# A change to a kernel

A Trainium2 kernel in raw Bass. Each change is traced through the code before it is run; then its result is given, and at the end why.

## The inputs

From the reference program:

~~~python
D_MODEL = 2048
BATCH = 1
SEQ = 256
DEPTH = 1
POOL_WINDOWS = (2, 4, 8, 16)
POOL_GROUPS = 4
POOL_WIDTH = D_MODEL // 2
POOL_GROUP_DIM = POOL_WIDTH // POOL_GROUPS
GLA_HEADS = 4
GLA_KEY_DIM = D_MODEL // 2
GLA_VALUE_DIM = D_MODEL
GLA_HEAD_K = GLA_KEY_DIM // GLA_HEADS
GLA_HEAD_V = GLA_VALUE_DIM // GLA_HEADS
GLA_GATE_RANK = 16
GLA_GATE_TAU = 16.0
GLA_CHUNK = 64
D_FF = -(-8 * D_MODEL // (3 * 256)) * 256
N_BRANCHES = 2
EPS = 1e-6
IN_SIZES = (POOL_WIDTH, GLA_KEY_DIM, GLA_KEY_DIM, GLA_VALUE_DIM, GLA_GATE_RANK, GLA_VALUE_DIM, N_BRANCHES * D_MODEL)
D_IN = sum(IN_SIZES)
DEPTH_2 = 2
MEM_TOKENS = 256
ROPE_THETA = 10000.0
Q_BLOCK = 128
MLA_HEADS = D_MODEL // 256
QK_NOPE_DIM = 128
QK_ROPE_DIM = 64
QK_HEAD_DIM = QK_NOPE_DIM + QK_ROPE_DIM
V_HEAD_DIM = 128
Q_LORA_RANK = D_MODEL // 4
KV_LORA_RANK = D_MODEL // 8
MLA_WIDTH = MLA_HEADS * V_HEAD_DIM
CONV_WIDTH = D_MODEL // 4
CONV_K = 3
MEM_HEADS = 4
MEM_HEAD_DIM = D_MODEL // 16
def setup_inputs(seed=0):
    out = dict(first_inputs(seed))
    for name, value in second_inputs(seed + 1).items():
        if name != "x":
            out[name + "_2"] = value
    return out
def setup_inputs(seed=0):
    import zlib
    import numpy as np
    out = dict(_drawn_inputs(seed))
    spreads = {}
    factors = {'b_branch_gates': 8.0,
     'q_norm_g_2': 8.0,
     'kv_norm_g_2': 8.0,
     'mem_norm_g_2': 8.0,
     'post_norm_g_2': 3.627}
    for name, (base, spread) in spreads.items():
        noise = np.random.default_rng([zlib.crc32(name.encode()), seed]).standard_normal(out[name].shape)
        drawn = base * np.exp(spread * noise) if base else spread * noise
        out[name] = __import__('jax').numpy.asarray(drawn.astype(out[name].dtype))
    for name, factor in factors.items():
        out[name] = (out[name] * factor).astype(out[name].dtype)
    return out
~~~

## The kernel

This version passes the check below. Parts that the changes do not touch are left out, as marked.

~~~python
from contextlib import ExitStack
import numpy as np
import concourse.bass as bass
from concourse import mybir
F32 = mybir.dt.float32
F32R = mybir.dt.float32r
I32 = mybir.dt.int32
ACT = mybir.ActivationFunctionType
ALU = mybir.AluOpType
AX = mybir.AxisListType
T = 256
DM = 2048
EPS = 1e-6
NRAW, NSPLIT, AHEAD = 6, 4, 3
LAST, NLAST = "o13", 8
LEVELS = (64, 32, 16, 8, 4, 2, 1)
REACH = 16
POOL = (26, 49)
DECAY = (56, 59, 62, 65)
# ... lines 20 to 26 stand in the diff
C_END = C_INV + 32
GAINS = {}
_at = 0
for _n, _w in (("mix_pre", 16), ("ffn_pre", 16), ("pre0", 16), ("pre1", 16), ("mem0", 16), ("mem1", 16),
# ... lines 31 to 35 left out
PARTS = ((0, 3), (3, 3), (6, 3), (9, 2))
KO = (12, 13, 14, 15, 0, 1, 2, 3, 4, 5, 8, 9, 10, 11, 6, 7)
def shape_constants():
    c = np.zeros((128, C_END), np.float32)
    c[:, C_ID:C_ID + 128] = np.eye(128, dtype=np.float32)
# ... lines 41 to 50 stand in the diff
        c[:, C_MASK + l * 128:C_MASK + (l + 1) * 128] = pair / 16.0
    inv = 1.0 / (np.float32(10000.0) ** (np.arange(0, 64, 2, dtype=np.float32) / np.float32(64)))
    c[:, C_INV:C_INV + 32] = inv.astype(np.float32)
    pm = np.zeros((256, 4, 256), np.float64)
    for g, w in enumerate((2, 4, 8, 16)):
        for t in range(256):
            lo = max(t + 1 - w, 0)
            pm[lo:t + 1, g, t] = 1.0 / (t + 1 - lo)
            pm[t, g, t] -= 1.0
    pm = pm[ORDER][:, :, ORDER]
    pool = pm.astype(np.float32).reshape(2, 128, 1024).transpose(1, 0, 2).reshape(128, 2048)
    return c, np.ascontiguousarray(pool)
class Group:
    def __init__(self, name, act, cols, kts, per=2, gain=None, swap=False, ev=("d", 2)):
        self.name, self.act, self.cols, self.kts, self.per = name, act, cols, list(kts), per
        self.gain, self.swap, self.ev = gain, swap, ev
        self.n = sum(w for _, w in cols)
def weight_groups(a):
    k16 = range(16)
    out = []
    def add(name, act, w, c0, n=512, kts=k16, **more):
        out.append(Group(name, act, [(w[:, c0:c0 + n], n)], kts, **more))
# ... lines 73 to 79 stand in the diff
        add(f"v{h}", "hT", w_in, 3072 + 512 * h, ev=("a", 2))
        add(f"r{h}", "hT", w_in, 5136 + 512 * h, ev=("a", 2))
    for c in range(4):
        add(f"ga{c}", "hT", w_in, 7184 + 512 * c)
        add(f"gb{c}", "hT", w_in, 9232 + 512 * c)
        add(f"ya{c}", "paT", a["w_branch_a"][0], 512 * c, kts=range(8), ev=("d", 1))
        add(f"yb{c}", "oT", a["w_branch_b"][0], 512 * c, ev=("d", 1))
    for c in range(4):
        add(f"wo{c}", "mixT", a["w_out"][0], 512 * c, ev=("a" if c == 3 else "d", 2))
    add("mk0", "memT", a["w_mk_2"][0], 0, gain="mem0", ev=("a", 2))
    add("mv0", "memT", a["w_mv_2"][0], 0, gain="mem0", ev=("a", 2))
    def gate_up(part):
        c0, n = PARTS[part]
# ... lines 93 to 95 left out
    def down(part):
        c0, n = PARTS[part]
# ... lines 98 to 140 left out
class Plan:
    def __init__(self, groups):
        self.groups = groups
        self.g = {g.name: g for g in groups}
        self.first, self.end, self.evac, self.slabs, self.slab_at = {}, {}, {}, [], []
        self.split, self.loaded = [], []
        n, ev, ops, landed = 0, {"a": 0, "d": 0}, 0, [0] * NRAW
        for g in groups:
            self.first[g.name] = n
            at = 0
            while at < len(g.kts):
                kts = g.kts[at:at + (1 if n < 4 else g.per)]
# ... lines 153 to 191 left out
MEM_FROM, MEM_LOADS, MEM_SPLITS = ("d30", "o00"), ((-16, -15, 6, 10), (4, 5, 14, 20)), ((1, 5, 12, 16), (8, 12, 20, 26))
ROUNDS = ((56, 60, 63, 69), (70, 74, 77, 81), (96, 100, 103, 107), (118, 122, 125, 129), (140, 144, 147, 151),
          (158, 162, 165, 169))
# ... lines 195 to 201 stand in the diff
d_cm d_bi0 d_bi1 d_bc d_pos d_m0 d_m1 d_m2 d_m3 d_x d_out""".split() + [f"raw{i}" for i in range(NRAW)]
class Waits:
    def __init__(self, engine):
        self.engine, self.seen = engine, {}
    def wait_ge(self, sem, value):
        if self.seen.get(id(sem), 0) < value:
            self.seen[id(sem)] = value
            self.engine.wait_ge(sem, value)
class Memory:
    pass
def buffers(nc, ctx):
    m = Memory()
    base = 1152
    def at(name, shape, off, dt=F32):
        return nc.alloc_sbuf_tensor_at(name, shape, dt, offset=base + int(off * 1024))
# ... lines 217 to 219 left out
    m.pm = [ctx.enter_context(nc.psum_tensor(f"pm{i}", [128, 2, 512], F32)) for i in range(2)]
    m.pb = {i: ctx.enter_context(nc.psum_tensor(f"pb{i}", [128, 512], F32)) for i in (4, 5, 6, 7)}
    m.ident = at("ident", [128, 128], 0)
    m.gain = at("gain", [128, G_END], 0.5)
# ... lines 224 to 233 left out
    m.xT = at("xT", [128, 16, T], RB + 16)
    m.xsq = at("xsq", [128, 16, T], RC)
    m.xsum = at("xsum", [128, T], 204.5)
    m.warm = at("warm", [128, 512], 180, F32R)
    m.hT = halves("hT", 16, RA, RA + 16)
    m.p_tm = at("p_tm", [128, 2, 1024], RB)
    m.dT = at("dT", [128, 8, T], RB + 16)
    m.poolM = at("poolM", [128, 2, 4, T], RC + 16)
    m.wpool = at("wpool", [128, 8, T], RC + 24)
    m.paT = halves("paT", 8, RC + 32, RC + 40)
# ... lines 244 to 251 stand in the diff
    m.oT = [halves(f"oT{h}", 4, RC + 8 * h, RC + 8 * h + 4) for h in range(4)]
    m.ring = ([at(f"stg{i}", [128, 2, 512], 180 + 4 * i) for i in range(2)]
              + [at(f"g2{i}", [128, 2, 512], 200.5 + 4 * i) for i in range(2)])
    m.TMP = at("TMP", [128, 7, 128], 188)
    m.AT = at("AT", [128, 3, 128], 192)
    m.G = at("G", [128, 3, 2, 128], 193.5)
    m.E = at("E", [128, 8, 2, 2, 128], RB + 16)
# ... lines 259 to 263 left out
    m.msq = at("msq", [128, 16, T], RC + 40)
# ... lines 265 to 301 left out
    m.uT = [at(f"uT{l}", [128, 4, T], 200 + 8 * l) for l in range(2)]
    m.cT = [at(f"cT{l}", [128, 4, T], 204 + 8 * l) for l in range(2)]
# ... lines 304 to 309 left out
    m.neg_half, m.pf, m.ones, m.first = stat(2), stat(2), stat(1), stat(1)
# ... lines 311 to 318 left out
    def gcol(name, i):
        o = GAINS[name][0] + i
        return m.gain[:, o:o + 1]
    m.gcol = gcol
    return m
def strided(t, offset, *dims):
    whole = t[:]
    return bass.AP(whole.tensor, offset, [list(whole.ap[0])] + [list(d) for d in dims])
def key_columns(t, l, m):
    return strided(t, l * 512, (m, 2), (2 * m, 128 // m), (1, m))
def query_columns(t, l, m):
    return strided(t, l * 512 + 256, (m, 2), (2 * m, 128 // m), (1, m))
def woven(t, offset, m):
    return strided(t, offset, (256 + m, 2), (2 * m, 128 // m), (1, m))
def part(c):
    return slice(c * 512, (c + 1) * 512)
def piece(k):
    return next(i for i, (_, end) in enumerate(PIECES) if k < end)
def ready(p, act, k, layer):
    if act in ("hT", "x2T", "xT3"):
        n = {"hT": 0, "x2T": 0, "xT3": 16 * (layer + 1)}[act]
        return ("hT_l" if act == "hT" else "xt_l"), n + k + 1
# ... lines 341 to 352 left out
def sync_program(nc, s, m, a, cst, cpool, out, p):
# ... lines 354 to 356 left out
    def load(j):
        g, kts, _ = p.slabs[j]
        r = m.raw[j % NRAW][:, 0:len(kts) * g.n].rearrange("p (k n) -> p k n", n=g.n)
        o = 0
        for ap, n in g.cols:
            if j >= NRAW:
                w.wait_ge(s["lo"], p.split[j - NRAW])
# ... lines 364 to 369 left out
    def spread(dst, src):
        e.dma_start(dst[:, :], src.broadcast_to([128, DM])).then_inc(s["d_bc"], 16)
    def memory_again(n):
        for c in range(4):
            yield p.first[MEM_FROM[n]] + MEM_LOADS[n][c]
            if n:
                w.wait_ge(s["mm"], p.end["mv1"])
# ... lines 377 to 380 left out
    def background():
        yield 9
        e.dma_start(m.poolM[:, :, :, :].rearrange("p a g t -> p (a g t)"), cpool).then_inc(s["d_pm"], 16)
# ... lines 384 to 390 stand in the diff
        e.dma_start(m.cM[:, :], cst[:, C_M:C_M + 512]).then_inc(s["d_cm"], 16)
        e.dma_start(m.cMask[:, :], cst[:, C_MASK:C_MASK + 896]).then_inc(s["d_cm"], 16)
        b_br = a["b_branch_gates"][0]
        for n in range(8):
            c, br = n // 2, n % 2
            if c == 0:
                yield 76
                w.wait_ge(s["la_d"], 16)
            else:
                yield p.end[f"g{'ab'[br]}{c - 1}"] + 2
                w.wait_ge(s["ev_d"], p.evac[f"g{'ab'[br]}{c - 1}"])
            e.dma_start(m.BI[br][:, :], b_br[br:br + 1, part(c)].broadcast_to([128, 512])).then_inc(s[f"d_bi{br}"], 16)
        yield p.end["ya3"] + 1
        w.wait_ge(s["mm"], p.end["ya3"])
# ... lines 405 to 447 left out
    for half in range(2):
# ... lines 449 to 460 left out
        e.tensor_tensor(m.rs[name], m.var[name], m.neg_half, ALU.pow).then_inc(s["rstd"], 1)
    def last_part(dst, bc, loads):
        w.wait_ge(s["d_bc"], loads)
        for half in range(2):
            e.tensor_tensor(dst[:, half, part(3)], dst[:, half, part(3)], bc[:, part(3)], ALU.mult).then_inc(s["scl"], 1)
    inverse_root("x")
    for h in range(4):
        for half in range(2):
# ... lines 469 to 487 left out
    for half in range(2):
# ... lines 489 to 491 left out
def tensor_program(nc, s, m, p):
    e = nc.tensor
    w = Waits(e)
    pb, ident = m.pb, m.ident
# ... lines 496 to 499 left out
    def turn(b, j, src):
        w.wait_ge(s["d_id"], 16)
        for half in range(2):
            o = j * T + half * 128
            ins = e.transpose(pb[b][:, o:o + 128], src[half], ident[:, :])
        return ins
    def turn_pair(b, src, f0):
        for j in range(2):
            ins = turn(b, j, [src[:, half, (f0 + j) * 128:(f0 + j + 1) * 128] for half in range(2)])
        return ins
    def row_sums(at0, src, sem, value, done, stat):
        yield at0
        free(5)
        w.wait_ge(s["nh"], 2)
        w.wait_ge(s[sem], value)
        for half in range(2):
            ins = e.matmul(pb[5][:, half:half + 1], src[:, half * 128:half * 128 + 128], m.ones, start=True, stop=True)
        ins.then_inc(s[done], 1)
        bank[5] = ("st_v", RS[stat])
    def pool(c):
        for i in range(2):
            ft0 = 4 * c + 2 * i
            yield POOL[c] + i
            free(4 + i)
            w.wait_ge(s["ev_a"], p.evac[f"p{c}"])
            w.wait_ge(s["d_pm"], 16)
# ... lines 526 to 534 stand in the diff
            yield POOL[c] + 4 + i
            w.wait_ge(s["dT"], j + 1)
            w.wait_ge(s["d_wp"], 16)
            for f in range(2):
                for h in range(2):
                    ins = e.matmul(pb[4 + i][:, f * T:(f + 1) * T], m.wpool[:, ft0 + h, f * 128:(f + 1) * 128],
                                   m.dT[:, ft0 + h, :], start=(h == 0), stop=(h == 1))
            ins.then_inc(s["pool_m"], 1)
            bank[4 + i] = ("paT_l", 2 * j + 2)
    def decay():
        for i in range(4):
            half, c = i // 2, i % 2
# ... lines 547 to 555 stand in the diff
        for i in range(2):
            yield (p.end[f"qk{h}"] + 7 if h else QK0) + 2 * i
            free(6 + i)
            w.wait_ge(s["ev_a"], p.evac[f"qk{h}"])
# ... lines 560 to 566 stand in the diff
        V, E, AT = m.HV[h], m.E, m.AT
        at0 = p.end[f"v{h}"]
        yield at0 + 2
        free(4)
        w.wait_ge(s["la_d"], 16)
        w.wait_ge(s["d_cm"], 32)
        for half in range(2):
            for ft in range(2):
                c0, o = h * 256 + ft * 128, half * 256 + ft * 128
                ins = e.matmul(pb[4][:, o:o + 128], m.la[:, half, c0:c0 + 128], m.cM[:, half * 128:half * 128 + 128],
                               start=True, stop=True)
        ins.then_inc(s["sc_m"], 1)
        bank[4] = ("g_c", 2 * h + 1)
        for i in range(2):
# ... lines 581 to 583 left out
            for j in range(4):
                for ft in range(2):
                    ins = e.matmul(pb[4 + i][:, j * 128:j * 128 + 128], E[:, 4 * i + j, 0, ft, :], E[:, 4 * i + j, 1, ft, :],
                                   start=(ft == 0), stop=(ft == 1))
            ins.then_inc(s["lev_m"], 1)
# ... lines 589 to 632 left out
    def lat_turns(l, name, n, at0):
        S = m.S2[S2_OF[name]]
# ... lines 635 to 640 left out
    def attention(l, r, which):
        idx = 2 * (6 * l + r)
        if which == 0:
# ... lines 644 to 646 left out
            if r < 2:
# ... lines 648 to 650 left out
                for ln in range(2):
                    h = 2 * r + ln
                    for qh in range(2):
# ... lines 654 to 656 left out
                        ins = e.matmul(o, m.qmT[1][:, h, qs], m.mkS[0][:, h, :], start=False, stop=True)
                    ins.then_inc(s["sc"], 1)
            else:
# ... lines 660 to 665 left out
                def straight(qh):
                    qs = slice(qh * 128, qh * 128 + 128)
                    for ln in range(2):
# ... lines 669 to 671 left out
                        ins = e.matmul(o, ql_[:, ln, qs], kh_[:, ln, :], start=False, stop=(qh == 1))
# ... lines 673 to 685 left out
        if which == 1:
            for ln in range(2):
                free(6 + ln)
                w.wait_ge(s["ex"], 2 * (idx + ln) + 2)
                for kk in range(2):
                    ins = turn(6 + ln, kk, [m.P[ln][:, qh, kk * 128:kk * 128 + 128] for qh in range(2)])
                ins.then_inc(s["pt_t"], 1)
                bank[6 + ln] = ("pt_c", idx + ln + 1)
        if which == 2:
            for ln in range(2):
                h = 2 * r + ln if r < 2 else 2 * (r - 2) + ln
                w.wait_ge(s["pt_c"], idx + ln + 1)
                for qh in range(2):
                    for kk in range(2):
                        v = m.mv[l][:, kk, h * 128:h * 128 + 128] if r < 2 else m.vt[:, kk, h, :]
                        ins = e.matmul(pb[4 + ln][:, qh * 128:qh * 128 + 128], m.PT[ln][:, kk, qh * 128:qh * 128 + 128], v,
# ... lines 702 to 710 left out
    def uq_turn(l, j):
        S = m.S2[S2_OF[f"uq{j}"]]
        free(6)
        w.wait_ge(s["ev_a"], p.evac[f"uq{l}{j}"])
        for f in range(2):
            ins = turn(6, f, [S[:, half, f * 192:f * 192 + 128] for half in range(2)])
# ... lines 717 to 810 left out
    for i, g in enumerate(p.groups):
        acc = m.pm[i % 2]
# ... lines 813 to 815 left out
        for k in g.kts:
# ... lines 817 to 820 left out
            if k == g.kts[0] and i >= 2:
                before = p.groups[i - 2]
                w.wait_ge(s[f"ev_{before.ev[0]}"], p.evac[before.name])
            if n:
                w.wait_ge(s["lo"], p.split[j])
            if n == 0:
                w.wait_ge(s["hi"], p.split[j])
                w.wait_ge(s["hT_h"], 1)
# ... lines 829 to 833 left out
            if g.act in ("memA", "memB"):
                (ah, al), kk = (m.memA if g.act == "memA" else m.memB)[k // 8], k % 8
            else:
                ah, al = m.oT[k // 4] if g.act == "oT" else m.acts[g.act]
                kk = k % 4 if g.act == "oT" else k
            at0 = (n - p.slabs[j][2]) * g.n
# ... lines 840 to 849 stand in the diff
                    for half in range(2):
                        ins = e.matmul(acc[:, half, :], x[:, 0, half * 128:half * 128 + 128], y[:, c], start=(sem == "hi"),
                                       stop=False)
            else:
                for half in range(1 if g.name == LAST else 2):
                    t = slice(half * 128, half * 128 + 128)
                    o = acc[:, half, 0:g.n]
                    e.matmul(o, ah[:, kk, t], h[:, c], start=first, stop=False)
                    e.matmul(o, ah[:, kk, t], l[:, c], start=False, stop=False)
                    ins = e.matmul(o, al[:, kk, t], h[:, c], start=False, stop=last)
            if g.name != LAST:
                ins.then_inc(s["mm"], 1)
            elif last:
                ins.then_inc(s["half"], 1)
# ... lines 864 to 867 left out
    acc = m.pm[p.groups.index(g) % 2]
# ... lines 869 to 871 left out
        (ah, al), (h, l) = m.acts[g.act], (m.wh[p.slot[j]], m.wl[p.slot[j]])
# ... lines 873 to 875 left out
def scalar_program(nc, s, m, xT, gains, p):
    e = nc.scalar
    w = Waits(e)
    sq = [0]
# ... lines 880 to 899 left out
    def taken(i, name, dst, func=ACT.Copy, scale=None, n=512):
        acc = m.pm[p.groups.index(p.g[name]) % 2]
        w.wait_ge(s["mm"], p.end[name])
        for half in range(2):
            e.activation(dst[:, half, 0:n], acc[:, half, 0:n], func, scale=m.rs[scale][:, half:half + 1]
                         ).then_inc(s["ev_a"], 1)
    def out_squares(name, key, c):
        acc = m.pm[p.groups.index(p.g[name]) % 2]
        w.wait_ge(s["mm"], p.end[name])
        for half in range(2):
            squares(acc[:, half, :], m.ssq[key][:, half * 4 + c:half * 4 + c + 1])
    def out_last(name, dst):
        acc = m.pm[p.groups.index(p.g[name]) % 2]
        for half in range(2):
            e.activation(dst[:, half, part(3)], acc[:, half, :], ACT.Copy).then_inc(s["ev_a"], 1)
    def attention(l, r, which):
        idx = 2 * (6 * l + r)
        if which == 0:
            for ln in range(2):
                nb, ls = m.lane[ln][1], m.lane[ln][2]
# ... lines 920 to 933 left out
    def uq_taken(l, j):
        key = f"uq{j}"
        before = {"uq0": ("kv_t", l + 1), "uq1": ("qm_t", 2 * l + 2), "uq2": ("uq_t", 4 * l + 2),
# ... lines 937 to 952 left out
    def ukv_taken(l, j):
        name = f"ukv{l}{j}"
        acc = m.pm[p.groups.index(p.g[name]) % 2]
        S = m.S2[S2_OF[f"ukv{j}"]]
# ... lines 957 to 964 left out
        for half in range(2):
# ... lines 966 to 1000 left out
        for half in range(2):
            squares(m.X[:, half, part(c)], m.ssq[f"r{r}"][:, half * 4 + c:half * 4 + c + 1])
    def layer(l):
# ... lines 1004 to 1026 left out
        for half in range(2):
# ... lines 1028 to 1035 left out
        for half in range(2):
# ... lines 1037 to 1132 left out
        else:
            acc = m.pm[p.groups.index(p.g[LAST]) % 2]
            w.wait_ge(s["half"], 1)
            squares(acc[:, 0, :], m.ssq["lay1"][:, 3:4])
            w.wait_ge(s["mm"], p.end[LAST])
            squares(acc[:, 1, :], m.ssq["lay1"][:, 7:8])
    def background():
        w.wait_ge(s["d_g0"], 16)
        for k in range(16):
            yield k - 1 if k < 2 else k // 2
            w.wait_ge(s[f"d_t{piece(k)}"], 16)
            e.activation(m.hT[0][:, k, :], m.xT[:, k, :], ACT.Copy, scale=m.gcol("mix_pre", k)).then_inc(s["hT_h"], 1)
        for c in range(4):
            yield 9 + c
            e.activation(m.xsq[:, 4 * c:4 * c + 4, :], m.xT[:, 4 * c:4 * c + 4, :], ACT.Square).then_inc(s["xsq"], 1)
        def pooled(c):
            for i in range(2):
                yield POOL[c] + 5 + i
                w.wait_ge(s["pool_m"], 4 * c + 2 + i + 1)
                high_gain(4 + i, m.paT[0], 4 * c + 2 * i, "pool", 4 * c + 2 * i, "paT_h")
        yield POOL[0] - 3
        w.wait_ge(s["rstd"], RS["x"])
        taken(0, "p0", m.p_tm[:, :, part(0)], scale="x")
# ... lines 1156 to 1164 stand in the diff
            w.wait_ge(s["la_d"], 3 * i + 3)
            e.activation(m.latmp[:, i, :], m.latmp[:, i, :], ACT.Exp, scale=-1.0).then_inc(s["la_a"], 1)
        for h in range(4):
            yield p.end[f"qk{h}"] if h else QK0 - 4
            if h >= 2:
                w.wait_ge(s["qk_t"], 2 * h - 2)
                w.wait_ge(s["dg"], 2 * h - 2)
            taken(0, f"qk{h}", m.ring[h % 2], scale="x")
            if h == 0:
                yield DECAY[3] + 4
                for i in range(4):
                    w.wait_ge(s["la_a"], i + 1)
                    e.activation(m.latmp[:, i, :], m.latmp[:, i, :], ACT.Ln, bias=1.0).then_inc(s["la_a"], 1)
            for i in range(2):
                yield (p.end[f"qk{h}"] + 7 if h else QK0) + 1 + 2 * i
                w.wait_ge(s["xrd"], 4)
                w.wait_ge(s["pool_m"], 8)
                w.wait_ge(s["qk_t"], 2 * h + i + 1)
                e.activation((m.HQ, m.HK)[i][h][:, :, :, :].rearrange("p h f t -> p f h t"),
                             view(6 + i).rearrange("p f (h t) -> p f h t", h=2), ACT.Copy).then_inc(s["qk_c"], 1)
# ... lines 1185 to 1190 left out
            G = m.pb[4][:, :].rearrange("p (h f t) -> p h f t", h=2, f=2)
# ... lines 1192 to 1211 left out
        for c in range(4):
            for br in range(2):
                yield p.end[f"g{'ab'[br]}{c}"] + 2
                G = m.ring[2 * (c % 2) + br]
# ... lines 1216 to 1256 left out
        for q, (c0, n) in enumerate(PARTS):
# ... lines 1258 to 1270 left out
            if q == 1:
                for c in range(4):
                    yield p.end[f"d0{c}"]
                    acc = m.pm[p.groups.index(p.g[f"d0{c}"]) % 2]
                    w.wait_ge(s["mm"], p.end[f"d0{c}"])
                    w.wait_ge(s["xr"], 8)
                    e.activation(m.facc[:, :, part(c)], acc[:, :, :], ACT.Copy).then_inc(s["ev_a"], 1)
        for c in range(4):
            yield from memory_high(0, c)
            yield p.end[f"d3{c}"] + (c < 3)
            w.wait_ge(s["ev_d"], p.evac[f"d3{c}"])
# ... lines 1282 to 1288 left out
    for j, (g, kts, _) in enumerate(p.slabs):
# ... lines 1290 to 1293 left out
        r, h = m.raw[j % NRAW], m.wh[p.slot[j]]
        w.wait_ge(s[f"raw{j % NRAW}"], p.loaded[j])
        if p.slot[j] >= NSPLIT:
            w.wait_ge(s["mm"], p.end["gb1_"])
        elif j >= NSPLIT:
            w.wait_ge(s["mm"], p.slab_end(j - NSPLIT))
        if g.gain is None:
            n = len(kts) * g.n
            e.activation(h[:, 0:n], r[:, 0:n], ACT.Copy).then_inc(s["hi"], 1)
        else:
            for i, k in enumerate(kts):
                c = slice(i * g.n, (i + 1) * g.n)
                e.activation(h[:, c], r[:, c], ACT.Copy, scale=m.gcol(g.gain, k)).then_inc(s["hi"], 1)
    while due <= p.steps:
        due = next(bg, p.steps + 1)
def vector_program(nc, s, m, p):
# ... lines 1310 to 1314 left out
    def low(b, dst, k0, n, after, value, sem):
        w.wait_ge(s[after], value)
        e.tensor_tensor(dst[1][:, k0:k0 + n, :], view(b, n), dst[0][:, k0:k0 + n, :].bitcast(F32), ALU.subtract
                        ).then_inc(s[sem], 1)
    def low_gain(b, dst, k0, gname, g0, after, value, sem):
        w.wait_ge(s["d_gain"], 16)
        w.wait_ge(s[after], value)
        for j in range(2):
            e.scalar_tensor_tensor(dst[1][:, k0 + j, :], view(b)[:, j, :], m.gcol(gname, g0 + j),
                                   dst[0][:, k0 + j, :].bitcast(F32), ALU.mult, ALU.subtract).then_inc(s[sem], 1)
# ... lines 1325 to 1328 left out
            e.tensor_reduce(m.sum[name], src.rearrange("p (h c) -> p h c", h=2), AX.X, ALU.add).then_inc(s["st_r"], 1)
# ... lines 1330 to 1332 left out
        e.tensor_scalar(m.var[name], src, 1.0 / width, EPS, ALU.mult, ALU.add).then_inc(s["st_v"], 1)
# ... lines 1334 to 1351 left out
        e.tensor_scalar(m.var[name], m.pb[5][:, 0:2], 1.0 / DM, EPS, ALU.mult, ALU.add).then_inc(s["st_v"], 1)
    def banks(name):
        return m.pm[p.groups.index(p.g[name]) % 2]
    def scaled_out(name, dst, c, bc, loads, squares):
        acc = banks(name)
        w.wait_ge(s["sq"], squares)
        w.wait_ge(s["d_bc"], loads)
        for half in range(2):
            e.tensor_tensor(dst[:, half, part(c)], acc[:, half, :], bc[:, part(c)], ALU.mult).then_inc(s["ev_d"], 1)
    def add(r, tag, src, cs):
        for half in range(2):
            e.scalar_tensor_tensor(m.X[:, half, cs], src[:, half, cs], m.rs[tag][:, half:half + 1], m.X[:, half, cs],
                                   ALU.mult, ALU.add).then_inc(s["xr"], 1)
    def last_halves():
        acc, src = banks(LAST), m.ssq["lay1"].rearrange("p (h c) -> p h c", h=2)
# ... lines 1367 to 1372 left out
        for half in range(2):
# ... lines 1374 to 1377 left out
            e.tensor_tensor(m.WO2[:, half, part(3)], acc[:, half, :], m.BC3[:, part(3)], ALU.mult).then_inc(s["ev_d"], 1)
# ... lines 1379 to 1466 left out
    def attention(l, r, which):
        idx = 2 * (6 * l + r)
        scale = 128.0 ** -0.5 if r < 2 else 192.0 ** -0.5
        for ln in range(2):
            n = idx + ln
            mx, nb, ls, rl = m.lane[ln]
# ... lines 1473 to 1502 left out
    def uq_rope(l, j):
        S = m.S2[S2_OF[f"uq{j}"]][:, :, 0:384].rearrange("p a (h d) -> p a h d", h=2)
# ... lines 1505 to 1509 left out
    def layer(l):
# ... lines 1511 to 1536 left out
        for r in range(6):
# ... lines 1538 to 1555 left out
            if r == 5:
                yield p.end[f"xi{l}"]
                acc = banks(f"xi{l}")
                w.wait_ge(s["mm"], p.end[f"xi{l}"])
                w.wait_ge(s["ev_a"], p.evac[f"gc{l}"])
                for half in range(2):
                    e.scalar_tensor_tensor(m.S2[0][:, half, :], acc[:, half, :], m.rs[f"r{l + 1}"][:, half:half + 1],
                                           m.S2[0][:, half, :], ALU.mult, ALU.mult).then_inc(s["ev_d"], 1)
# ... lines 1564 to 1576 left out
        for ft in range(4):
            if ft % 2 == 0:
                yield L + 175 + ft
            n = 20 * l + 5 * ft
            c0, c1, c2 = (m.gcol(f"conv{l}", 4 * i + ft) for i in range(3))
            u, v = m.uT[l][:, ft, :], m.cT[l][:, ft, :]
# ... lines 1583 to 1598 stand in the diff
        w.wait_ge(s["ev_a"], p.evac[f"gt{l}2"])
        for half in range(2):
            e.scalar_tensor_tensor(m.gates[2][:, half, :], acc[:, half, :], m.rs[f"r{l + 1}"][:, half:half + 1],
                                   m.gates[2][:, half, :], ALU.mult, ALU.mult).then_inc(s["ev_d"], 1)
        for i in range(2):
            yield L + 186 + i
            cv = m.cT[l][:, 2 * i:2 * i + 2, :]
            w.wait_ge(s["gb_t"], 2 * l + i + 1)
            w.wait_ge(s["cv_d"], 20 * l + 20)
            e.tensor_tensor(cv, view(6 + i), cv, ALU.mult).then_inc(s["gbm"], 1)
            w.wait_ge(s["c_h"], 2 * l + i + 1)
            e.tensor_tensor(m.yT[1][:, 8 + 2 * i:10 + 2 * i, :], cv, m.yT[0][:, 8 + 2 * i:10 + 2 * i, :].bitcast(F32),
                            ALU.subtract).then_inc(s["c_l"], 1)
# ... lines 1612 to 1621 left out
    def diagonal(h):
        yield DECAY[3] + 11 if h == 0 else p.end[f"qk{h}"] + 7
        w.wait_ge(s["ev_a"], p.evac[f"qk{h}"])
# ... lines 1625 to 1630 left out
    def head(h):
        at0 = p.end[f"v{h}"]
        E, AT, G = m.E, m.AT, m.G
        for n, (l, mm) in enumerate(WORKED):
            yield at0 + 4 + n
            w.wait_ge(s["g_c"], 2 * h + 2)
# ... lines 1637 to 1664 stand in the diff
                ke, qe = key_columns(E, l, mm), query_columns(E, l, mm)
            if l == 6:
                e.tensor_copy(ke, keys).then_inc(s["e_m"], 1)
            else:
                e.tensor_tensor(ke, ke, keys, ALU.mult).then_inc(s["e_m"], 1)
            e.tensor_tensor(qe, qe, queries, ALU.mult).then_inc(s["e_m"], 1)
        n = 8 * h
        for i in range(2):
            yield at0 + 23 + i
# ... lines 1674 to 1684 left out
        e.tensor_scalar(AT[:, 2, :], m.pb[5][:, 384:512], 1.0 / 16.0, None, ALU.mult).then_inc(s["at_d"], 1)
# ... lines 1686 to 1688 left out
        for half in range(2):
# ... lines 1690 to 1696 left out
        for half in range(2):
# ... lines 1698 to 1713 left out
            e.tensor_copy(m.dT[:, ft0:ft0 + 2, :], view(4 + i)).then_inc(s["dT"], 1)
# ... lines 1715 to 1718 left out
    def decay():
        for i in range(4):
# ... lines 1721 to 1725 left out
            lo, tm = m.la[:, half, part(c)], m.latmp[:, i, :]
            e.scalar_tensor_tensor(tm, m.pb[4 + i % 2][:, :], m.rs["x"][:, half:half + 1], m.BI[c][:, :], ALU.mult, ALU.add
                                   ).then_inc(s["la_d"], 1)
            w.wait_ge(s["la_d"], 3 * i + 1)
            e.tensor_scalar(lo, tm, 0.0, None, ALU.min).then_inc(s["la_d"], 1)
            w.wait_ge(s["la_d"], 3 * i + 2)
            e.scalar_tensor_tensor(tm, lo, -2.0, tm, ALU.mult, ALU.add).then_inc(s["la_d"], 1)
        for i in range(4):
            yield DECAY[3] + 6 + i
            lo = m.la[:, i // 2, part(i % 2)]
            w.wait_ge(s["la_a"], 4 + i + 1)
            e.tensor_tensor(lo, lo, m.latmp[:, i, :], ALU.subtract).then_inc(s["la_d"], 1)
    def background():
        w.wait_ge(s["d_g0"], 16)
        for k in range(16):
            yield k - 1 if k < 2 else k // 2
            w.wait_ge(s["hT_h"], k + 1)
            e.scalar_tensor_tensor(m.hT[1][:, k, :], m.xT[:, k, :], m.gcol("mix_pre", k), m.hT[0][:, k, :].bitcast(F32),
                                   ALU.mult, ALU.subtract).then_inc(s["hT_l"], 1)
        yield from squares_added(m.xsq, m.xsum, "xsq", "xrd", (11, 13, 14, 15, 16))
# ... lines 1746 to 1751 stand in the diff
            yield from diagonal(h)
            yield from head(h)
        for c in range(4):
            for br in range(2):
                name = f"g{'ab'[br]}{c}"
                yield p.end[name]
                acc, G = banks(name), m.ring[2 * (c % 2) + br]
                w.wait_ge(s["mm"], p.end[name])
                w.wait_ge(s[f"d_bi{br}"], 16 * c + 16)
                w.wait_ge(s["qk_t"], 8)
# ... lines 1762 to 1764 left out
                for half in range(2):
                    e.scalar_tensor_tensor(G[:, half, :], acc[:, half, :], m.rs["x"][:, half:half + 1], m.BI[br][:, :],
                                           ALU.mult, ALU.add).then_inc(s["ev_d"], 1)
            for br in range(2):
                name = f"y{'ab'[br]}{c}"
                yield p.end[name]
                acc, G = banks(name), m.ring[2 * (c % 2) + br]
                w.wait_ge(s["mm"], p.end[name])
                w.wait_ge(s["sig"], 2 * c + br + 1)
                e.tensor_tensor(G[:, :, :], acc[:, :, :], G[:, :, :], ALU.mult).then_inc(s["ev_d"], 1)
# ... lines 1775 to 1811 left out
        for q, (c0, n) in enumerate(PARTS):
            for c in range(c0, c0 + n):
                yield p.end[f"fu{c}"]
                acc, S = banks(f"fu{c}"), m.FST[c % 2]
# ... lines 1816 to 1823 left out
            for d in ((1,) if q == 2 else (2, 3) if q == 3 else ()):
                for c in range(4):
# ... lines 1826 to 1829 left out
                    acc = banks(name)
# ... lines 1831 to 1835 left out
                    for half in range(2):
                        e.tensor_tensor(m.facc[:, half, part(c)], acc[:, half, :], m.facc[:, half, part(c)], ALU.add
                                        ).then_inc(s["ev_d"], 1)
                    if d == 3 and c < 3:
                        yield p.end[name] + 1
                        w.wait_ge(s["sq"], SQ[f"d{c}"])
# ... lines 1842 to 1854 left out
    for j, (g, kts, _) in enumerate(p.slabs):
        while p.ahead(step) < j:
            step += 1
        while due < step:
            due = next(bg, p.steps + 1)
        r, h, l = m.raw[j % NRAW], m.wh[p.slot[j]], m.wl[p.slot[j]]
        w.wait_ge(s["hi"], p.split[j])
        if g.gain is None:
            n = len(kts) * g.n
            e.tensor_tensor(l[:, 0:n], r[:, 0:n], h[:, 0:n].bitcast(F32), ALU.subtract).then_inc(s["lo"], 1)
        else:
            w.wait_ge(s["d_gain"], 16)
            for i, k in enumerate(kts):
                c = slice(i * g.n, (i + 1) * g.n)
                e.scalar_tensor_tensor(l[:, c], r[:, c], m.gcol(g.gain, k), h[:, c].bitcast(F32), ALU.mult, ALU.subtract
                                       ).then_inc(s["lo"], 1)
    while due <= p.steps:
        due = next(bg, p.steps + 1)
def build(nc, a, cst, cpool, gains, out):
    with ExitStack() as ctx:
        s = {n: ctx.enter_context(nc.semaphore(n)) for n in SEMAPHORES}
# ... lines 1876 to 1886 left out
_INS = ["x", "w_in", "w_gate_up", "b_gate", "w_pool", "w_branch_a", "w_branch_b", "b_branch_gates", "w_out",
        "norm_mix_post", "w_ffn_gate", "w_ffn_up", "w_ffn_down", "norm_ffn_post", "positions_2", "w_in_2",
        "w_uq_2", "w_ukv_2", "w_mk_2", "w_mv_2", "w_o_2", "post_norm_g_2"]
def layout(inputs):
# ... lines 1891 to 1899 left out
    return np.ascontiguousarray(np.concatenate([np.asarray(cols[n]).reshape(-1, 128).T for n in GAINS], axis=1))
def kernel(**inputs):
# ... lines 1902 to 1904 left out
    c, pool = shape_constants()
    arrays = {n: np.ascontiguousarray(inputs[n]) for n in _INS}
    arrays["gains"] = layout(inputs)
# ... lines 1908 to 1913 stand in the diff
    for n, v in arrays.items():
        feed[f"in_{n}"] = v
        a[n] = nc.dram_tensor(f"in_{n}", v.shape, mybir.dt.from_np(v.dtype), kind="ExternalInput").ap()
    out = nc.dram_tensor("out_0", (1, T, DM), F32, kind="ExternalOutput").ap()
    build(nc, a, a["cst"], a["cpool"], a["gains"], out)
    r = _run(nc, [feed], core_ids=[0])
    return np.asarray(r.results[0]["out_0"])[:, np.argsort(ORDER)]
~~~

## The check

Each version is built for the chip and then run in the instruction-level simulator with its race detector on. The run must end, and the outputs must be finite and agree with the reference within bounds. A version can fail by a data race, a semaphore race, a deadlock, NaN or inf, wrong values, a read of memory that it has not written, or a refusal by the build. The simulator fills memory that was never written with NaN and refuses most reads of bytes that still belong to an earlier tile. The race detector takes semaphore waits and drains, with what follows from them, as order. Queue order serves between TensorE's matmuls and transposes, except in the row-tile case below; on another engine it does not order a compute instruction's write after an earlier compute instruction's read, whatever the distance. It also counts as data races, when nothing orders them, two engines on one PSUM bank and 32-partition quadrant, reads included; two matmuls from different row tiles of one tiling mode into one bank and quadrant; and two Pool instructions in which different Q7 cores both read or both write the same 16 partitions, the cores being counted from each operand's start partition. A wait on an engine's compute instruction covers its earlier compute instructions. Most reads of SBUF or PSUM bytes last written under another tensor's name are refused, padding included.

## Change 1, to the kernel above

~~~diff
--- before.py
+++ after.py
@@ -20,7 +20,7 @@
 QK0 = 72
 TWO_PI = 6.283185307179586
 BIG = 12582912.0
-ORDER = list(range(128)) + list(range(255, 127, -1))
+ORDER = list(range(127, -1, -1)) + list(range(128, 256))
 WORKED = ((0, 64), (7, 128), (1, 32), (2, 16), (3, 8), (4, 4), (5, 2), (6, 1))
 DIFFS = {0: 2, 7: 6, 1: 8, 2: 10, 3: 12, 4: 14, 5: 16, 6: 17}
 C_ID, C_M, C_UL, C_MASK, C_INV = 0, 128, 384, 640, 640 + 896
@@ -41,10 +41,10 @@
     i = np.arange(128)
     chunk = (i[:, None] // 64 == i[None, :] // 64) / 16.0
     upto = i[:, None] <= i[None, :]
-    c[:, C_M:C_M + 128] = chunk * upto
-    c[:, C_M + 128:C_M + 256] = chunk * upto.T
-    c[:, C_UL:C_UL + 128] = i[:, None] < i[None, :]
-    c[:, C_UL + 128:C_UL + 256] = i[:, None] > i[None, :]
+    c[:, C_M:C_M + 128] = chunk * upto.T
+    c[:, C_M + 128:C_M + 256] = chunk * upto
+    c[:, C_UL:C_UL + 128] = i[:, None] > i[None, :]
+    c[:, C_UL + 128:C_UL + 256] = i[:, None] < i[None, :]
     for l, m in enumerate(LEVELS):
         b = i // m
         pair = (b[:, None] // 2 == b[None, :] // 2) & (b[:, None] != b[None, :])
@@ -73,7 +73,7 @@
     w_in = a["w_in"][0]
     for c in range(2):
         add(f"p{c}", "hT", w_in, 512 * c, ev=("a", 2))
-    add("g", "hT", w_in, 5120, 16, per=16, swap=True, ev=("a", 1))
+    add("g", "hT", w_in, 5120, 16, per=16, swap=True, ev=("d", 1))
     for h in range(4):
         out.append(Group(f"qk{h}", "hT", [(w_in[:, 1024 + 256 * h:1280 + 256 * h], 256),
                                           (w_in[:, 2048 + 256 * h:2304 + 256 * h], 256)], k16, ev=("a", 2)))
@@ -195,7 +195,7 @@
 UQ_N, UQ_R, UK = (71, 91, 113, 135), (79, 95, 117, 139), (93, 115, 137, 155)
 S2_OF = {"ql": 0, "kv": 1, "qm": 0, "uq0": 1, "uq1": 0, "ukv0": 1, "uq2": 0, "ukv1": 1, "uq3": 0, "ukv2": 1, "gc": 0,
          "ukv3": 1}
-SEMAPHORES = """mm hi lo ev_a ev_d nh sq st_r st_v rstd scl sq0 warm xsq xrd xss msq mrd mss hT_h hT_l pool_m dT paT_h paT_l la_m la_d la_a qk_t
+SEMAPHORES = """mm hi lo ev_a ev_d nh sq st_r st_v rstd scl sq0 warm xsq xrd xss msq mrd mss hT_h hT_l pool_m dT paT_h paT_l gu g_h la_m la_d la_a qk_t
 qk_c sc_m g_c sd sc_e e_m lev_m dg at_d av_m on_d oT_t oT_h oT_l sig mix_d mix_t mix_h mix_l mem_h mem_l rp rp_a xr xt_t
 xt_h xt_l mk_t mk_c f_t f_h f_l fs_d sc mx ex rl pt_t pt_c pv ys yt_t y_h y_l ql_t ql_h ql_l kv_t kv_h kv_l kp_t kp_c qm_t
 qm_c qm_l mk_h mk_l kp_l uq_t uq_c uq_l uqr_t uqr_c uqr_l uk_t uk_c uk_l u_t u_c cv_d gb_t gbm c_h c_l half d_id d_t0 d_t1 d_t2 d_t3 d_t4 d_t5 d_t6 d_g0 d_gain d_pm d_wp d_wgu d_bg
@@ -244,8 +244,9 @@
     m.BI = [at(f"bi{i}", [128, 512], 196.5 + 2 * i) for i in range(2)]
     m.la = at("la", [128, 2, 1024], RB + 8)
     m.latmp = at("latmp", [128, 4, 512], RB + 24)
-    m.wgu = at("wgu", [16, 1024], 214.5)
-    m.glrT = at("glrT", [16, T], 218.5)
+    m.wgu = at("wgu", [96, 1024], 214.5)
+    m.wguS = at("wguS", [96, 1024], 200.5, F32R)
+    m.glrT = at("glrT", [96, T], 218.5, F32R)
     m.HV = [at(f"hv{h}", [128, 2, 512], RC + 8 * h) for h in range(4)]
     m.HQ = [at(f"hq{h}", [128, 2, 2, 128], RC + 8 * h + 4) for h in range(4)]
     m.HK = [at(f"hk{h}", [128, 2, 2, 128], RC + 8 * h + 6) for h in range(4)]
@@ -384,7 +385,7 @@
         yield 13
         e.dma_start(m.wpool[:, :, :], a["w_pool"][0].rearrange("g (c p) d -> p (g c) d", p=128)).then_inc(s["d_wp"], 16)
         yield 30
-        e.dma_start(m.wgu[:, :], a["w_gate_up"][0]).then_inc(s["d_wgu"], 16)
+        e.dma_start(m.wgu[:, :], a["w_gate_up"]).then_inc(s["d_wgu"], 16)
         for c in range(2):
             e.dma_start(m.BI[c][:, :], a["b_gate"][0:1, part(c)].broadcast_to([128, 512])).then_inc(s["d_bg"], 16)
         yield 50
@@ -526,9 +527,9 @@
             for f in range(2):
                 early, late = (m.p_tm[:, h, (ft0 + f) * 128:(ft0 + f + 1) * 128] for h in range(2))
                 win, o = m.poolM[:, :, ft0 // 2, :], f * T
-                e.matmul(pb[4 + i][:, o:o + 128], early, win[:, 0, 0:128], start=True, stop=True)
-                e.matmul(pb[4 + i][:, o + 128:o + T], late, win[:, 1, 128:T], start=True, stop=False)
-                ins = e.matmul(pb[4 + i][:, o + T - REACH:o + T], early, win[:, 0, T - REACH:T], start=False, stop=True)
+                e.matmul(pb[4 + i][:, o:o + 128 + REACH], early, win[:, 0, 0:128 + REACH], start=True, stop=False)
+                ins = e.matmul(pb[4 + i][:, o + 128:o + T], late, win[:, 1, 128:T], start=False, stop=True,
+                               skip_group_check=True)
             ins.then_inc(s["pool_m"], 1)
         for i in range(2):
             ft0, j = 4 * c + 2 * i, 2 * c + i
@@ -547,9 +548,9 @@
             b = 4 + i % 2
             yield DECAY[i]
             free(b)
-            w.wait_ge(s["ev_a"], p.evac["g"])
-            w.wait_ge(s["d_wgu"], 16)
-            e.matmul(pb[b][:, :], m.glrT[:, half * 128:half * 128 + 128], m.wgu[:, part(c)], start=True, stop=True
+            w.wait_ge(s["ev_d"], p.evac["g"])
+            w.wait_ge(s["gu"], 2)
+            e.matmul(pb[b][:, :], m.glrT[:, half * 128:half * 128 + 128], m.wguS[:, part(c)], start=True, stop=True
                      ).then_inc(s["la_m"], 1)
             bank[b] = ("la_d", 3 * i + 1)
     def qk_turns(h):
@@ -560,7 +561,7 @@
             for j in range(2):
                 cols = slice((2 * i + j) * 128, (2 * i + j + 1) * 128)
                 blocks = [m.ring[h % 2][:, half, cols] for half in range(2)]
-                ins = turn(6 + i, j, blocks if i else blocks[::-1])
+                ins = turn(6 + i, j, blocks[::-1] if i else blocks)
             ins.then_inc(s["qk_t"], 1)
             bank[6 + i] = ("qk_c", 2 * h + i + 1)
     def head(h):
@@ -840,10 +841,11 @@
             c = slice(at0, at0 + g.n)
             first, last = k == g.kts[0], k == g.kts[-1]
             if g.swap:
-                o = acc[0:g.n, 0, 0:T]
-                e.matmul(o, h[:, c], ah[:, kk, :], start=first, stop=False)
-                e.matmul(o, l[:, c], ah[:, kk, :], start=False, stop=False)
-                ins = e.matmul(o, h[:, c], al[:, kk, :], start=False, stop=last)
+                o = acc[0:96, 0, 0:T]
+                hs, ls = (strided(x, at0, (0, 6), (1, 16)) for x in (h, l))
+                e.matmul(o, hs, ah[:, kk, :], start=first, stop=False)
+                e.matmul(o, ls, ah[:, kk, :], start=False, stop=False)
+                ins = e.matmul(o, hs, al[:, kk, :], start=False, stop=last)
             elif n == 0:
                 for x, y, sem in ((ah, h, "hi"), (al, h, "hT_l"), (ah, l, "lo")):
                     w.wait_ge(s[sem], 1)
@@ -1156,9 +1158,12 @@
         yield from pooled(0)
         yield p.end["p1"]
         taken(0, "p1", m.p_tm[:, :, part(1)], scale="x")
+        yield p.end["g"] - 6
+        w.wait_ge(s["d_wgu"], 16)
+        e.activation(m.wguS[:, :], m.wgu[:, :], ACT.Copy).then_inc(s["gu"], 1)
         yield p.end["g"]
         w.wait_ge(s["mm"], p.end["g"])
-        e.activation(m.glrT[0:16, :], m.pm[0][0:16, 0, 0:T], ACT.Copy).then_inc(s["ev_a"], 1)
+        e.activation(m.glrT[:, :], m.pm[0][0:96, 0, 0:T], ACT.Copy).then_inc(s["g_h"], 1)
         yield from pooled(1)
         for i in range(4):
             yield DECAY[i] + 3
@@ -1583,16 +1588,14 @@
             w.wait_ge(s["u_c"], 2 * l + 2)
             e.tensor_scalar(v, u, c1, None, ALU.mult).then_inc(s["cv_d"], 1)
             w.wait_ge(s["cv_d"], n + 1)
-            before, after = (strided(m.uT[l], ft * T + o, (d, 2), (1, 127)) for o, d in ((0, 129), (1, 127)))
-            of_before, of_after = (strided(m.cT[l], ft * T + o, (d, 2), (1, 127)) for o, d in ((1, 127), (0, 129)))
+            before, after = (strided(m.uT[l], ft * T + o, (d, 2), (1, 127)) for o, d in ((1, 127), (0, 129)))
+            of_before, of_after = (strided(m.cT[l], ft * T + o, (d, 2), (1, 127)) for o, d in ((0, 129), (1, 127)))
             e.scalar_tensor_tensor(of_before, before, c0, of_before, ALU.mult, ALU.add).then_inc(s["cv_d"], 1)
             w.wait_ge(s["cv_d"], n + 2)
             e.scalar_tensor_tensor(of_after, after, c2, of_after, ALU.mult, ALU.add).then_inc(s["cv_d"], 1)
             w.wait_ge(s["cv_d"], n + 3)
-            e.scalar_tensor_tensor(v[:, 127:128], u[:, 255:256], c2, v[:, 127:128], ALU.mult, ALU.add
-                                   ).then_inc(s["cv_d"], 1)
-            e.scalar_tensor_tensor(v[:, 255:256], u[:, 127:128], c0, v[:, 255:256], ALU.mult, ALU.add
-                                   ).then_inc(s["cv_d"], 1)
+            e.scalar_tensor_tensor(v[:, 0:1], u[:, 128:129], c2, v[:, 0:1], ALU.mult, ALU.add).then_inc(s["cv_d"], 1)
+            e.scalar_tensor_tensor(v[:, 128:129], u[:, 0:1], c0, v[:, 128:129], ALU.mult, ALU.add).then_inc(s["cv_d"], 1)
         yield p.end[f"gb{l}_"]
         acc = banks(f"gb{l}_")
         w.wait_ge(s["mm"], p.end[f"gb{l}_"])
@@ -1637,28 +1640,28 @@
             if h:
                 w.wait_ge(s["lev_m"], 2 * h)
             if l == 7:
-                end, middle = (G[:, b, :, c:c + 1].broadcast_to([128, 2, 64]) for b, c in ((0, 127), (1, 64)))
-                e.tensor_tensor(E[:, 7, 0, :, 64:128], end, G[:, 0, :, 64:128], ALU.subtract).then_inc(s["sd"], 1)
+                end, middle = (G[:, b, :, c:c + 1].broadcast_to([128, 2, 64]) for b, c in ((0, 0), (1, 63)))
+                e.tensor_tensor(E[:, 7, 0, :, 0:64], end, G[:, 0, :, 0:64], ALU.subtract).then_inc(s["sd"], 1)
                 w.wait_ge(s["sd"], 17 * h + DIFFS[0])
-                e.tensor_tensor(E[:, 7, 0, :, 0:64], E[:, 0, 0, :, 0:64], end, ALU.add).then_inc(s["sd"], 1)
-                e.tensor_copy(E[:, 7, 1, :, 64:128], G[:, 1, :, 64:128]).then_inc(s["sd"], 1)
-                e.tensor_tensor(E[:, 7, 1, :, 0:64], G[:, 1, :, 0:64], middle, ALU.add).then_inc(s["sd"], 1)
+                e.tensor_tensor(E[:, 7, 0, :, 64:128], E[:, 0, 0, :, 64:128], end, ALU.add).then_inc(s["sd"], 1)
+                e.tensor_copy(E[:, 7, 1, :, 0:64], G[:, 1, :, 0:64]).then_inc(s["sd"], 1)
+                e.tensor_tensor(E[:, 7, 1, :, 64:128], G[:, 1, :, 64:128], middle, ALU.add).then_inc(s["sd"], 1)
                 continue
             if l != 6:
-                to = strided(G, mm - 1, (257, 2), (2 * mm, 128 // mm), (0, mm))
-                e.tensor_tensor(key_columns(E, l, mm), to, woven(G, 0, mm), ALU.subtract).then_inc(s["sd"], 1)
+                to = strided(G, 256 + mm - 1, (257, 2), (2 * mm, 128 // mm), (0, mm))
+                e.tensor_tensor(key_columns(E, l, mm), to, woven(G, 256, mm), ALU.subtract).then_inc(s["sd"], 1)
             if l == 0:
-                e.tensor_copy(query_columns(E, l, mm), woven(G, 256, mm)).then_inc(s["sd"], 1)
+                e.tensor_copy(query_columns(E, l, mm), woven(G, 0, mm)).then_inc(s["sd"], 1)
             else:
-                since = strided(G, 256 + mm, (255, 2), (2 * mm, 128 // mm), (0, mm))
-                e.tensor_tensor(query_columns(E, l, mm), woven(G, 256, mm), since, ALU.subtract).then_inc(s["sd"], 1)
+                since = strided(G, mm, (255, 2), (2 * mm, 128 // mm), (0, mm))
+                e.tensor_tensor(query_columns(E, l, mm), woven(G, 0, mm), since, ALU.subtract).then_inc(s["sd"], 1)
         for n, (l, mm) in enumerate(WORKED):
             if n % 2 == 0:
                 yield at0 + 13 + n
             w.wait_ge(s["qk_c"], 2 * h + 2)
             w.wait_ge(s["sc_e"], 8 * h + n + 1)
             if l == 7:
-                keys, queries = m.HK[h][:, 0, :, :], m.HQ[h][:, 0, :, :]
+                keys, queries = m.HK[h][:, 1, :, :], m.HQ[h][:, 1, :, :]
                 ke, qe = E[:, 7, 0, :, :], E[:, 7, 1, :, :]
             else:
                 keys, queries = woven(m.HK[h], 0, mm), woven(m.HQ[h], 0, mm)
@@ -1746,6 +1749,13 @@
         yield 21
         token_variance("x", "xss")
         yield from pooled(0)
+        yield p.end["g"] - 4
+        w.wait_ge(s["gu"], 1)
+        e.tensor_tensor(m.wguS[32:64, :], m.wgu[32:64, :], m.wguS[32:64, :].bitcast(F32), ALU.subtract).then_inc(s["gu"], 1)
+        yield p.end["g"] + 1
+        w.wait_ge(s["g_h"], 1)
+        e.tensor_tensor(m.glrT[64:96, :], m.pm[0][64:96, 0, 0:T], m.glrT[64:96, :].bitcast(F32), ALU.subtract
+                        ).then_inc(s["ev_d"], 1)
         yield from pooled(1)
         yield from decay()
         for h in range(4):
@@ -1908,6 +1918,10 @@
     arrays["x"], arrays["positions_2"] = (np.ascontiguousarray(arrays[n][:, ORDER]) for n in ("x", "positions_2"))
     for n, v in (("xT", arrays["x"]), ("memT", np.asarray(inputs["mem_2"]))):
         arrays[n] = np.ascontiguousarray(v[0].T.reshape(16, 128, T).transpose(1, 0, 2))
+    gate_up = np.zeros((96, 1024), np.float32)
+    for o in (0, 32, 64):
+        gate_up[o:o + 16] = arrays["w_gate_up"][0]
+    arrays["w_gate_up"] = gate_up
     arrays["cst"] = c
     arrays["cpool"] = pool
     a, feed = {}, {}
~~~

### Trace

1. Hunks in order.
 - ORDER: half 0 reversed, half 1 natural.
 - C_M and C_UL: the two 128-column blocks swap triangles.
 - Group "g": evacuation moves from ("a", 1) to ("d", 1).
 - SEMAPHORES: adds gu and g_h.
 - Buffers: wgu [96,1024], new wguS at 200.5 (F32R), glrT [96,T] F32R.
 - The wgu DMA moves 96 rows.
 - pool(): two matmuls instead of three, banks 4 and 5.
 - decay(): waits ev_d and gu, reads wguS.
 - qk_turns: the swap of halves moves from q to k.
 - "g" matmuls: stationary repeated six times, output partitions 0:96.
 - ACT: writes wguS and glrT, increments gu and g_h.
 - Conv: shifts mirrored.
 - head(): G and E indices mirrored.
 - DVE: two new low-part subtractions.
 - Host: w_gate_up becomes [96,1024], zero padded.

2. Pool. For f=0, o=0: `early` goes to columns 0:144 with start=True, stop=False; `late` goes to 128:256 with start=False. Does the second add onto stale data in 144:255? The Trainium skill's PSUM page says a start clears the bits of the whole 2 KiB bank over the quadrants written. So 144..255 are clear and overwritten, while 128..143 are set and accumulate. For f=1, o=256: the start clears f=0's bits but not its finished data; 400..511 are overwritten. Tokens 128..142 sit at positions 128..142 and need early tokens through a window of 16, which lies inside 128:144. Early tokens need no late ones. poolM is permuted by ORDER on both axes. Correct.

3. C_M. pb[4] holds the sum over i of la[i] times cM[i,t]. Half 0 reversed needs i >= t, which is `upto.T`; half 1 needs i <= t. Both match, and `chunk` keeps each sum inside 64 positions.

4. Head indices. HK block 0 is now half 1 and block 1 half 0; HQ block 0 is half 0 and block 1 half 1. `woven(…, 0, mm)` takes even blocks of block 0 and odd blocks of block 1. Keys are thus half 1 even (earlier, natural) and half 0 odd (earlier, reversed). Queries are half 0 even and half 1 odd, both later.

5. G offsets, mm=64. Keys: `to` starts at 256+63=319, half 1 position 63, then 319+257=576=512+64, G[:,2] position 64. `woven(G, 256, mm)` reads half 1 even and G[:,2] odd. Does G[:,2] hold half 0? The old query line `woven(G, 256, mm)` read G[:,2] paired with half 0 queries, so the passing values require that copy. Queries: `since` starts at mm in half 0, then mm+255 = 256+mm-1 in half 1, the last earlier token each time. At mm=1 the keys' `to` ends at 513+254=767, the last of 768. In bounds.

6. Level 7. `end` is G[0] column 0, the total of half 0's later chunk (positions 0..63). `middle` is G[1] column 63, the total of half 1's first chunk. E[:,0,0,:,64:128] holds the level-0 half 0 odd keys, because key_columns' second index lands at 64..127. Adding `end` gives decay to the half's end. Queries 64:128 add `middle`. HK[:,1] is half 0 and HQ[:,1] half 1. The waited number `17*h + DIFFS[0]` still covers the two level-0 increments, and four increments remain for l=7. UL now selects i>j for half 0, matching odd-key, even-query entries. Closed.

7. Conv. v[0..126] and v[129..255] take c0 times u[1..127] and u[128..254]: the previous token in each half. The after operands mirror that. Token 127 at position 0 takes c2 times u[128]; token 128 at position 128 takes c0 times u[0]. Five cv_d increments per ft remain, with the n+3 wait before the edges.

8. Gate matmul. `strided(x, at0, (0, 6), (1, 16))` yields 96 stationary columns, giving 96 output partitions, all written. Group index is 2, so pm[0]. x keeps its dim 0. Contraction later: rows 0:32 are high by high, 32:64 high glrT by low wguS, 64:96 low glrT by high wguS. Rows 16..31 of each block meet zero weights. The three products are the wanted split.

9. Who writes those bytes? wgu: 96 rows by DMA. wguS: ACT after d_wgu, gu=1; DVE waits gu 1, rewrites 32:64, gu=2. glrT: ACT all 96 rows, g_h=1; DVE waits it, rewrites 64:96, ev_d=1. PE waits ev_d and gu>=2. Could gu>=1 be met by another increment? The DVE one comes only after its own wait, so no. The removed d_wgu wait on PE is implied through ACT.

10. PSUM bank 0: ACT reads, then DVE after g_h; qk0 uses pm[1]. The next user of pm[0] is group 4, whose wait takes `before.ev[0]`, now "d", so it follows DVE and thereby ACT. DVE's operands start in one quadrant each time (32, 32, 32 and 64, 64, 64), with at most one PSUM input. No collision.

11. Space and aliasing: wguS spans 200.5 to 204.5, ending where xsum starts; it overlays ring[2] exactly. Ring[2] is first written by ACT for r0, after mm reaches p.end["r0"], and PE issued the decay matmuls before. Matmuls complete in program order as the skill's TensorE page states, so readers are done. Apart from `uT0` at 200, other residents of 200.5 would stand in omitted lines.

12. Deadlock? Ends: p1 32, g 48. ACT at 42 needs the DMA that sync issues at 30; DVE at 44 needs ACT at 42; ACT at 48 needs PE's g, whose splits came earlier; DVE at 49 needs ACT at 48; PE at 56 needs DVE. No cycle. g's ev_d is the first on DVE, before any gate group's.

13. F32R matmul operands: glrT and wguS are each written by ACT or DVE as F32R, so both are rounded at the writer. Semaphores total about 137, against the 256 on the core, of which some are reserved.

14. Nothing found fails. The riskiest new access is the late pool matmul into partly unwritten columns, closed by the bank-wide clear of the preceding start. Remaining doubt lies in omitted lines that may depend on ORDER or on bytes near 200.5. The forecast is a pass.

Verdict before the run: it passes the check (chance of passing: 86 in 100).

### Result

The version was refused by the build.

~~~text
AssertionError: matmul: the stationary operand (lhsT) lowers to [[1024, 128], [0, 6], [1, 16]], which must be a [K, M] pattern with exactly one free dimension (got 3 dims including the partition dim); slice or rearrange lhsT so its free dims merge (the compiler back end: "RHS AP can only have one free dimension")
  line 1932, in kernel: build(nc, a, a["cst"], a["cpool"], a["gains"], out)
  line 1890, in build: tensor_program(nc, s, m, p)
  line 846, in tensor_program: e.matmul(o, hs, ah[:, kk, :], start=first, stop=False)
~~~

## Trying a fix

The message refuses the stationary operand at line 846, `e.matmul(o, hs, ah[:, kk, :], start=first, stop=False)`: its pattern is [[1024, 128], [0, 6], [1, 16]]. The first pair is 128 partitions with a row of 1024. The other two come from `strided(x, at0, (0, 6), (1, 16))`. A step of 0 taken six times cannot merge with sixteen unit steps, so two free dimensions remain where one is allowed. The change's `hs, ls` line set this off; `ls` has the same shape and would be refused next. Step 8 counted 96 columns but not dimensions.

A repair that keeps the 96-row decay matmul must supply three copies of the sixteen gate rows in `glrT`, and finite values between them. With `per=16`, repeating weight columns in memory needs 96 times 16, or 1536 columns, against a row of 1024. Repeating at the PSUM evacuation leaves the weight slabs as they are. The low block moves to partition 0, so that the subtraction keeps one start partition.

~~~diff
--- before.py
+++ after.py
@@ -842,9 +842,8 @@
             first, last = k == g.kts[0], k == g.kts[-1]
             if g.swap:
-                o = acc[0:96, 0, 0:T]
-                hs, ls = (strided(x, at0, (0, 6), (1, 16)) for x in (h, l))
-                e.matmul(o, hs, ah[:, kk, :], start=first, stop=False)
-                e.matmul(o, ls, ah[:, kk, :], start=False, stop=False)
-                ins = e.matmul(o, hs, al[:, kk, :], start=False, stop=last)
+                o = acc[0:g.n, 0, 0:T]
+                e.matmul(o, h[:, c], ah[:, kk, :], start=first, stop=False)
+                e.matmul(o, l[:, c], ah[:, kk, :], start=False, stop=False)
+                ins = e.matmul(o, h[:, c], al[:, kk, :], start=False, stop=last)
             elif n == 0:
                 for x, y, sem in ((ah, h, "hi"), (al, h, "hT_l"), (ah, l, "lo")):
@@ -1164,5 +1163,8 @@
         yield p.end["g"]
         w.wait_ge(s["mm"], p.end["g"])
-        e.activation(m.glrT[:, :], m.pm[0][0:96, 0, 0:T], ACT.Copy).then_inc(s["g_h"], 1)
+        e.activation(m.glrT[:, :], m.wgu[:, 0:T], ACT.Copy).then_inc(s["g_h"], 1)
+        w.wait_ge(s["g_h"], 1)
+        for o in (0, 32, 64):
+            e.activation(m.glrT[o:o + 16, :], m.pm[0][0:16, 0, 0:T], ACT.Copy).then_inc(s["g_h"], 1)
         yield from pooled(1)
         for i in range(4):
@@ -1754,6 +1756,6 @@
         e.tensor_tensor(m.wguS[32:64, :], m.wgu[32:64, :], m.wguS[32:64, :].bitcast(F32), ALU.subtract).then_inc(s["gu"], 1)
         yield p.end["g"] + 1
-        w.wait_ge(s["g_h"], 1)
-        e.tensor_tensor(m.glrT[64:96, :], m.pm[0][64:96, 0, 0:T], m.glrT[64:96, :].bitcast(F32), ALU.subtract
+        w.wait_ge(s["g_h"], 4)
+        e.tensor_tensor(m.glrT[0:16, :], m.pm[0][0:16, 0, 0:T], m.glrT[0:16, :].bitcast(F32), ALU.subtract
                         ).then_inc(s["ev_d"], 1)
         yield from pooled(1)
~~~

Both stationary slices are now sixteen unit steps. Copying `wgu[:, 0:T]` first writes all 96 rows of `glrT`; the unused rows hold the host's zeros. ACT waits for that copy, then raises `g_h` to 4, and DVE subtracts after it; `ev_d` still rises once. Blocks 0, 32 and 64 give low by high, high by low and high by high. New risk: ACT moves rows from partition 0 to 32 and 64. Faults behind the refusal, in the pool groups or near 200.5, remain possible. Chance of passing: 77 in 100.

The patched version stopped with an error in the simulator.

~~~text
RuntimeError: I-2201: start=True matmul into pb4 clears the has_written bits of its PSUM bank on partitions 0-127 while an accumulation group is still open there (no stop=True yet): that group's next start=False matmul would overwrite its partial sums instead of accumulating
~~~

### A second try, on top of the first

The first refusal is gone: the kernel builds, and the simulator now shows a second fault that the refusal hid. The message names `pb4`, used in `pool` as `pb[4 + i]` with i=0. For f=0 the change's first matmul opens a group over columns 0 to 143 with `stop=False`. The next covers 128 to 255 with `start=False, stop=True, skip_group_check=True`. It reaches outside the opened columns and leaves 0 to 127 untouched; likely the skipped check also keeps it from closing the group. For f=1 `start=True` then clears the bank's bits while that group is open. Step 2 weighed the bits, not the open group. Bank 5 repeats the slip.

A repair can close each group before the next start. The earlier three-matmul form did so, its closing matmul inside the opened columns; only `REACH` moves, to 128.

~~~diff
--- before.py
+++ after.py
@@ -528,7 +528,7 @@
                 early, late = (m.p_tm[:, h, (ft0 + f) * 128:(ft0 + f + 1) * 128] for h in range(2))
                 win, o = m.poolM[:, :, ft0 // 2, :], f * T
-                e.matmul(pb[4 + i][:, o:o + 128 + REACH], early, win[:, 0, 0:128 + REACH], start=True, stop=False)
-                ins = e.matmul(pb[4 + i][:, o + 128:o + T], late, win[:, 1, 128:T], start=False, stop=True,
-                               skip_group_check=True)
+                e.matmul(pb[4 + i][:, o:o + 128], early, win[:, 0, 0:128], start=True, stop=True)
+                e.matmul(pb[4 + i][:, o + 128:o + T], late, win[:, 1, 128:T], start=True, stop=False)
+                ins = e.matmul(pb[4 + i][:, o + 128:o + 128 + REACH], early, win[:, 0, 128:128 + REACH], start=False, stop=True)
             ins.then_inc(s["pool_m"], 1)
         for i in range(2):
~~~

The first half is a group of its own; the second is opened over 128 to 255 and closed by a matmul within it, as in the version that passed. The second start clears bits only, not the finished first half, and columns 128 to 143 still receive late plus early terms. `pool_m` rises as before. What remains is whatever the early stop hid: the partition moves into `glrT`, the bytes at 200.5, and left-out lines tied to `ORDER`. Chance of passing: 77 in 100.

The patched version passed the check.

The run confirms both repairs together, in the build and the simulator; the patched version was not run on a chip. For the check the patch cures the fault: the operand is again a plain slice, and the three products of step 8 remain. It gives up the 96-row PSUM output and the two-matmul pool. No run isolates `skip_group_check` as the reason that the group stayed open, so that "likely" stays a guess.

## Why change 1 failed

The deciding rule is in the build's message: here, without `perf_mode=DoubleRow`, a stationary operand has exactly one free dimension. Without `perf_mode=DoubleRow`, two free dimensions that both count more than one serve only if they merge, which needs an outer step equal to the inner count times the inner step. The kernel before the change was protected by `h[:, c]`, a plain slice of 16 columns.

The second rule is the simulator's: a `start=True` matmul without `skip_group_check` may not enter a bank where a group on the same partitions is still open. Here the check guards bookkeeping, since nothing more was to be added to the columns of f=0 when f=1 started, and step 2's account of the bits gives the right sums. Before the change, each pool group began and ended within the columns that its first matmul opened.

On a chip. The build refuses this version, so no program exists and nothing reaches a chip.

The trace in hindsight. Step 8 is where the refused line passed. It says that the strided operand "yields 96 stationary columns" and adds "x keeps its dim 0" before it turns to the contraction. The number of free dimensions was never checked, though the printed body of `strided` appends one pair per argument. Step 13 examined the dtype of other matmul operands and passed over the shape of this one.

Step 2 called the pool "Correct" from the written-bits and the window, and step 14 summed up the first as "closed by the bank-wide clear". Neither asked whether the group of f=0 was closed before f=1 started. The run after the first try shows that the check asks this too.

Step 5 takes its bound from a case that the code never builds. It places the key operand `to` at mm=1, but `WORKED` pairs mm=1 with level 6, and `if l != 6` skips that subtraction. The smallest key case is mm=2: 257 + 257 + 252 = 766, still inside 768.

To carry over. When a change gives a matmul without `perf_mode=DoubleRow` a hand-built stationary operand, write out its lowered [step, count] pairs and check that the free ones merge into one. A repeat with step 0 over a run of 16 does not merge. When it regroups matmuls in one PSUM bank, also check that each group is closed before the next start on the same partitions there.
